# A change to a kernel

A Trainium2 kernel in raw Bass. Each change is traced through the code before it is run; then its result is given, and at the end why.

## The inputs

From the reference program:

~~~python
D_MODEL = 1024
BATCH = 1
SEQ = 256
DEPTH = 2
N_A = DEPTH // 2
N_B = DEPTH - N_A
HEAD_DIM = 64
MIX_WIDTH = D_MODEL
MEM_HEADS = 4
MEM_WIDTH = MEM_HEADS * HEAD_DIM
MEM_LEN = 256
CONV_CH = MIX_WIDTH - MEM_WIDTH
CONV_K = 3
NSA_HEADS = CONV_CH // HEAD_DIM
NSA_KV_GROUPS = 2
NSA_HPG = NSA_HEADS // NSA_KV_GROUPS
N_BRANCH = 3
NSA_Q_WIDTH = NSA_HEADS * HEAD_DIM
NSA_GATE_WIDTH = NSA_HEADS * N_BRANCH
CMP_LEN = 32
CMP_STRIDE = 16
CMP_HIDDEN = 256
SEL_BLOCK = 64
SEL_TOPK = 16
N_LOCAL_SEL = 2
WINDOW = 512
Q_BLOCK = 128
REL_BUCKETS = 32
REL_MAX_DIST = 1024
FF_DIM = 4 * D_MODEL
EPS = 1e-6
NEG = -1e30
FORCE_SCORE = 1e4
DEPTH_2 = 1
CHUNK = 64
NORM_EPS = 1e-6
RWKV_HEAD = 64
RWKV_WIDTH = D_MODEL
RWKV_HEADS = RWKV_WIDTH // RWKV_HEAD
DECAY_LORA = 64
AAA_LORA = 64
GATE_LORA = 128
RWKV_GN_EPS = 64e-5
RWKV_SPLITS = (RWKV_WIDTH, 2 * RWKV_WIDTH, 3 * RWKV_WIDTH, 3 * RWKV_WIDTH + DECAY_LORA, 3 * RWKV_WIDTH + DECAY_LORA + AAA_LORA)
SSD_WIDTH = 2 * D_MODEL
def setup_inputs(seed=0):
    out = dict(first_inputs(seed))
    for name, value in second_inputs(seed + 1).items():
        if name != "x":
            out[name + "_2"] = value
    return out
def setup_inputs(seed=0):
    import zlib
    import numpy as np
    out = dict(_drawn_inputs(seed))
    spreads = {}
    factors = {'b_q_gain': 5.214,
     'k_gain': 3.906,
     'mem_norm': 4.303,
     'mem_q_gain': 8.0,
     'mem_k_gain': 4.683,
     'b_gate_2': 3.558,
     'rwkv_w_decay_2': 4.713,
     'rwkv_k_k_2': 8.729,
     'rwkv_ln_g_2': 5.847,
     'rwkv_ln_b_2': 8.0,
     'ssd_norm_g_2': 3.428,
     'b_router_group_2': 38.469,
     'b_router_expert_2': 42.945,
     'cmp_pos': 2.811,
     'rwkv_r_k_2': 4.353,
     'ffn_norm_g_2': 4.361}
    for name, (base, spread) in spreads.items():
        noise = np.random.default_rng([zlib.crc32(name.encode()), seed]).standard_normal(out[name].shape)
        drawn = base * np.exp(spread * noise) if base else spread * noise
        out[name] = jnp.asarray(drawn.astype(out[name].dtype))
    for name, factor in factors.items():
        out[name] = (out[name] * factor).astype(out[name].dtype)
    return out
~~~

## The kernel

This version passes the check below. Parts that the changes do not touch are left out, as marked.

~~~python
from contextlib import ExitStack, contextmanager
import numpy as np
import concourse.bass as bass
from concourse import mybir
F32 = mybir.dt.float32
F32R = mybir.dt.float32r
BF16 = mybir.dt.bfloat16
I32 = mybir.dt.int32
ALU = mybir.AluOpType
ACT = mybir.ActivationFunctionType
AX = mybir.AxisListType
P = 128
S = 256
NT = S // P
D = 1024
KD = D // P
HD = 64
NEG = -1e30
EPS = 1e-6
CONV_CH = 768
NH = CONV_CH // HD
G = 2
HPG = NH // G
MW = 256
MH = MW // HD
M = 256
FF = 4096
NBK = 32
# ... lines 29 to 72 left out
    hot = np.zeros((P, 512))
# ... lines 74 to 90 left out
        self.eng, self.sem, self.n = eng, sem, 0
# ... lines 92 to 97 left out
    pe.matmul(dst, left[0], right[0], start=start, stop=False, skip_group_check=inside)
    pe.matmul(dst, left[0], right[1], start=False, stop=False, skip_group_check=inside)
    return pe.matmul(dst, left[1], right[0], start=False, stop=stop, skip_group_check=inside)
# ... lines 101 to 103 left out
        self.src = []
        self.need = {}
        self.done = {}
        self.issued = 0
    def count(self):
        loads = [0] * RING
        for n, src in enumerate(self.src):
# ... lines 111 to 114 left out
        _, kc, cols = self.src[n]
        return self.slots[:, n % RING, 0:kc * cols].rearrange("p (k c) -> p k c", k=kc)
    def arrived(self, pe, n):
        pe.wait_ge(self.sems[n % RING], self.need[n])
        return self.view(n)
    def load(self, sp, n):
        src, kc, cols = self.src[n]
        before = [u for u in range(n - RING, -1, -RING) if self.src[u] is not None][:1]
        if before and before[0] in self.done:
            sp.wait_ge(*self.done[before[0]])
        sp.dma_start(self.view(n), src).then_inc(self.sems[n % RING], 16)
    def prefetch(self, sp, end):
        while self.issued < min(end + RING, len(self.src)):
            if self.src[self.issued] is not None:
                self.load(sp, self.issued)
            self.issued += 1
def program(nc, a, out, at, dumps=()):
    with ExitStack() as ctx:
        seen = {}
        def sb(name, shape, dt=F32, on=None):
            seen[name] = seen.get(name, 0) + 1
            name = name if seen[name] == 1 else f"{name}_{seen[name]}"
            return (on or ctx).enter_context(nc.sbuf_tensor(name, shape, dt))
        used, cooling = [], []
        def sem(name):
            used.append(nc.alloc_semaphore(name=f"{name}_{len(seen)}_{len(used)}"))
            return used[-1]
# ... lines 142 to 150 left out
        def meeting():
            with nc.Block() as block:
                yield block
            end_stage()
        ps = ctx.enter_context(nc.psum_tensor("ps", [P, 8, 512], F32))
        slots = sb("weight_slots", [P, RING, KD * UC])
        n_const = max(e for _, e in at.values())
        const = sb("const", [P, n_const])
        x = sb("x", [P, NT, D])
        hT = sb("hT", [P, KD, S])
        def c_(name):
            lo, hi = at[name]
            return const[:, lo:hi]
        ident = c_("ident")
# ... lines 165 to 170 left out
                    def _(sp):
                        sp.dma_start(dd, t[tuple(slice(None) for _ in t.shape)]).then_inc(ds, 16)
                        sp.wait_ge(ds, 16)
        stream = Stream(slots, [ctx.enter_context(nc.semaphore(f"weights_landed_{s}")) for s in range(RING)])
        unit = {}
# ... lines 176 to 183 left out
        def columns(w, c0, c1, rows=D):
# ... lines 185 to 223 left out
        def stage(name, n_jobs, produce, consume, on_vector=lambda j: j % 2 == 0, uses=(), loads=()):
# ... lines 225 to 230 left out
            with meeting() as block:
# ... lines 232 to 248 left out
                def _(act):
                    chain = Chain(act, chain_a)
                    for j in range(n_jobs):
                        if not on_vector(j):
                            act.wait_ge(full, j + 1)
                            consume(act, j, bank(j), chain, False).then_inc(free_a, 1)
                @block.sync
                def _(sp):
                    for dst, src in loads:
                        sp.dma_start(dst, src).then_inc(loaded, 16)
                    if uses:
                        stream.prefetch(sp, max(dict(uses)) + 1)
# ... lines 261 to 267 stand in the diff
            followed = sem(name + "_followed")
            half_chunks = KD // 2
            n_banks = 8
            bank = lambda j: ps[:, j % n_banks]
            nth = lambda j: sum(on_vector(i) == on_vector(j) for i in range(j + 1))
# ... lines 273 to 276 left out
            for _, _, products in units:
                n_used += 1
                whole[1].append((used, n_used))
                done = [p[0] for p in products if p[6]]
# ... lines 281 to 284 left out
            with ExitStack() as on:
# ... lines 286 to 299 left out
                def programme(split_w, split_h, empty, later=None):
# ... lines 301 to 315 left out
                            for j in whole[0][n - 1] if n else ():
                                later(j)
                    if later:
# ... lines 319 to 324 stand in the diff
                            for half in range(2):
                                _, w = piece(2 * n + half)
                                for step, (job, kind, c0, width, t, first, last) in \
                                        [(s, p) for s in steps(2 * n + half) for p in products]:
                                    if job == products[0][0]:
                                        whole_piece = step.stop == half_chunks
                                        pe.wait_ge(w_lo, 2 * n + half + 2 if whole_piece else 1)
# ... lines 332 to 334 left out
                                    if half == 0 and first and job >= n_banks:
                                        b = job - n_banks
                                        pe.wait_ge(free_v if on_vector(b) else free_a, nth(b))
# ... lines 338 to 407 left out
        def token_products(u0, n_units, width=UC):
            return [(u0 + n, 0, [(n * NT + t, "token", 0, width, t, True, True) for t in range(NT)])
                    for n in range(n_units)]
        def copy(eng, vector, dst, src):
            return eng.tensor_copy(dst, src) if vector else eng.activation(dst, src, ACT.Copy)
        def feature_chunk(pe, u, c0, width, dst, src=None):
# ... lines 414 to 417 left out
        def token_tile(pe, u, c0, width, t, dst, src=None, first=True, last=True):
# ... lines 419 to 433 left out
        cols = sb("cols", [P, 3, P])
        col_at = {}
        n_loads = 0
        row_list = []
# ... lines 438 to 447 left out
        def col(name, i, n=1):
            tile, r = col_at[name]
            return cols[:, tile, r + i:r + i + n]
        gain_rows = [("q_gain", a["b_q_gain"], 64), ("k_gain", a["k_gain"], 192), ("mem_q_gain", a["mem_q_gain"], 128),
                     ("mem_k_gain", a["mem_k_gain"], 128), ("d_skip", a["ssd_d_2"], 32),
                     ("b_rg", a["b_router_group_2"], NG), ("b_re", a["b_router_expert_2"], NE)]
        ssd_cols = sb("ssd_cols", [SH, 4])
        gains = sb("gains", [P, sum(n for _, _, n in gain_rows)])
        g_at, r = {}, 0
        for name, _, n in gain_rows:
            g_at[name] = (r, n)
            r += n
        def everywhere(v, n, off=0):
            return bass.AP(v.tensor, v.offset + off, [[0, P], [1, n]])
        def gain(name, i=0, n=HD):
            lo = g_at[name][0] + i
            return gains[:, lo:lo + n]
        first = ctx.enter_context(ExitStack())
        acs_row = nc.dram_tensor("acs_row", [SH, S], F32, kind="Internal").ap()
        gate_row = nc.dram_tensor("gate_row", [NE, S], F32, kind="Internal").ap()
        dist_row = nc.dram_tensor("dist_row", [NH, 512], F32, kind="Internal").ap()
# ... lines 469 to 545 stand in the diff
                stat = sb(name + "_stat", [P, 2, NT], on=on)
                diag = sb(name + "_diag", [P, NT, P], on=on)
                squares, rooted, scale = sem(name + "_squares"), sem(name + "_rooted"), sem(name + "_scale")
                turned, led = sem(name + "_turned"), sem(name + "_led")
                in_parts = [o for o in outs if isinstance(o[2], list)]
                plain = [o for o in outs if not isinstance(o[2], list)]
                with meeting() as block:
                    @block.scalar
                    def _(act):
                        act.activation(squared[:, 0, :], src[:, 0, :], ACT.Square, scale=D ** -0.5,
                                       accum_out=stat[:, 0, 0:1]).then_inc(squares, 1)
# ... lines 557 to 601 left out
                        pool.tensor_tensor(stat[:, 1, :], stat[:, 0, :], c_("minus_half")[:, 0:NT], ALU.pow)\
                            .then_inc(rooted, 1)
                    @block.sync
                    def _(sp):
                        if sync:
                            sync(sp)
        def head_norm(name, items, copies=()):
            sums, means, added, roots, scale = (sem(f"{name}_{s}") for s in ("squares", "means", "added", "roots", "scale"))
            with meeting() as block:
                @block.scalar
                def _(act):
                    for dst, src, sq, st, g, k in items:
                        act.activation(sq, src, ACT.Square, scale=HD ** -0.5 / k).then_inc(sums, 1)
# ... lines 615 to 619 left out
                        half = c_("minus_half")[0:n_rows, 0:n_tiles * n_heads].rearrange("p (t h) -> p t h", h=n_heads)
# ... lines 621 to 624 left out
                def _(dve):
                    for n, (dst, src, sq, st, g, k) in enumerate(items):
                        dve.wait_ge(sums, n + 1)
                        dve.tensor_reduce(st[:, 0], sq, AX.X, ALU.add).then_inc(means, 1)
# ... lines 629 to 631 left out
                    for n, (dst, src, sq, st, g, k) in enumerate(items):
                        shape = list(src.shape)
                        dve.wait_ge(roots, n + 1)
                        dve.tensor_tensor(sq, src, st[:, 1].unsqueeze(3).broadcast_to(shape), ALU.mult)\
                            .then_inc(scale, 1)
                        dve.wait_ge(scale, at + 1)
                        for d in dst:
                            dve.tensor_tensor(d, sq, g.unsqueeze(1).unsqueeze(1).broadcast_to(shape), ALU.mult)
# ... lines 640 to 671 stand in the diff
                (sem(f"{name}_{s}") for s in ("scored", "added", "topped", "exped", "scaled", "turned", "taken",
                                              "given", "emptied", "chain"))
            emptied_before, given_after, added_after = [0] * (n + 1), [0] * (n + 1), [0] * (n + 1)
# ... lines 675 to 679 left out
            with ExitStack() as on:
# ... lines 681 to 700 left out
                with meeting() as block:
# ... lines 702 to 746 left out
                    def _(dve):
                        chain = Chain(dve, chain_sem)
                        def maxima(i):
# ... lines 750 to 769 left out
                            for parity in range(2):
                                for k in range(it["per"] // 2):
                                    lo = k * 2 * it["keys"]
                                    last = dve.tensor_tensor(
# ... lines 774 to 779 left out
                            dve.tensor_reduce(segments(top, i), packed(i).rearrange("p (s c) -> p s c", c=it["keys"]),
                                              AX.X, ALU.max, negate=True).then_inc(topped, 1)
# ... lines 782 to 861 left out
            def consume(eng, j, bank, chain, vector):
                half, t = divmod(j, NT)
                dst = x[:, t, half * UC:(half + 1) * UC]
                return eng.tensor_tensor(dst, dst, bank, ALU.add)
            split_stage(name, token_products(u0, 2), consume, src, on_vector=lambda j: True, depth=2)
        def turn_into(name, src, chunks, dst, dst0=0, scale=None):
            def produce(pe, j, bank):
                for t in range(NT):
                    mm = pe.transpose(bank[:, t * P:(t + 1) * P], src[:, t, j * P:(j + 1) * P], ident)
                return mm
# ... lines 872 to 878 left out
        def turn_into_pair(name, src, chunks, pair, scale=None):
# ... lines 880 to 890 left out
                def _(act):
                    for c in range(chunks):
                        act.wait_ge(turned, c + 1)
                        act.activation(pair[0][:, c, :], ps[:, c % 8, 0:S], ACT.Copy, scale=scale(c) if scale else 1.0)\
                            .then_inc(led, 1)
# ... lines 896 to 906 left out
        def mlp(layer, h_pair):
# ... lines 908 to 921 left out
            with ExitStack() as on:
# ... lines 923 to 933 left out
                with meeting() as block:
# ... lines 935 to 1026 left out
                    def _(sp):
                        stream.prefetch(sp, u0)
                        with sp.Fori(0, trips - 1) as i:
                            for n in range(RING):
                                sp.wait_ge(w_lo, i * (body * pieces) + 2 * (n + 1))
                                sp.dma_start(stream.view(u0 + n), (up_v, down_v)[n % 2][i + 1, n // 2])\
                                    .then_inc(stream.sems[n], 16)
                        for n in range(RING):
# ... lines 1035 to 1079 stand in the diff
                qn = sb("mq_n", [P, NT, MW], on=on)
                sq = sb("mq_sq", [P, NT, MW], on=on)
                st = sb("mq_st", [P, 2, NT, MH], on=on)
                head_norm(f"mq{layer}", [([heads(qn)], heads(q), heads(sq), st,
                                          gain("mem_q_gain", layer * HD), HD ** -0.5)])
                turn_into(f"mq_turn{layer}", qn, MW // P, qT)
        def memory_item(layer, t, qT, chunk0, empty):
            rows = lambda parity: slice(parity * HD, (parity + 1) * HD)
            return dict(
                kind="mem", t=t, per=2, keys=M, factors=[], taker="scalar",
                scores=[(a_, k * M, M, qT[rows(a_), k, t * P:(t + 1) * P], mem_kT[rows(a_), layer, k, :])
                        for k in range(2) for a_ in range(2)],
                values=[(chunk0 + k, a_, mem_v[:, layer, kt, (2 * k + a_) * HD:(2 * k + a_ + 1) * HD],
# ... lines 1093 to 1103 stand in the diff
                v={b: sb(f"{b}_v", [P, NT, G * HD], on=on) for b in ("s", "w")},
                kcT=sb("c_kT", [P, G, NC], on=on), vc=sb("c_v", [P, G, 4, HD], on=on))
        def shared_kv(sh, hkv):
            with ExitStack() as on2:
                kv = sb("kv_rest", [P, NT, 4 * G * HD], on=on2)
                pair = sb("cmp_pairs", [P, 2, G, S], on=on2)
                flat = sb("cmp_flat", [P, 2, CMP_L // 2, G * NC], on=on2)
                u0 = unit["kv"]
                def produce(pe, j, bank):
# ... lines 1113 to 1157 left out
                def turn(pe, j, bank):
                    for k in range(2):
                        mm = pe.transpose(bank[:, k * P:k * P + G * NC], hidden[:, j, k * P:(k + 1) * P],
                                          ident[0:G * NC, 0:G * NC])
                    return mm
# ... lines 1163 to 1218 left out
                cat = sb("cat", [P, KD, S], on=on)
# ... lines 1220 to 1245 left out
                mqT = sb("mq_T", [P, MW // P, S], on=on)
# ... lines 1247 to 1339 left out
                    def _(act):
                        for n in range(CH):
                            act.wait_ge(turned, n + 1)
                            act.activation(pair[0][:, :, n * CT:(n + 1) * CT],
                                           ps[:, n].rearrange("p (c s) -> p c s", c=RC), ACT.Copy).then_inc(led, 1)
# ... lines 1345 to 1588 left out
                def _(pe):
                    for n, (g, p, s) in enumerate(order):
                        if s >= 0:
                            pe.wait_ge(taken, n - 1)
                            products(pe, g, p, s).then_inc(made, 1)
# ... lines 1594 to 1946 left out
                    def _(act):
                        for t in range(NT):
                            for g in range(SG):
                                act.activation(junk[:, t, g * GW:(g + 1) * GW], u_out[:, t, g * GW:(g + 1) * GW],
                                               ACT.Square, accum_out=st[:, 0, t, g:g + 1]).then_inc(sums, 1)
# ... lines 1952 to 1960 left out
                    def _(pool):
                        for t in range(NT):
                            pool.wait_ge(scaled, t + 1)
                            pool.tensor_tensor(st[:, 1, t], st[:, 0, t], c_("minus_half")[:, 0:SG], ALU.pow).then_inc(rooted, 1)
        def project(name, u0, src, dst, parts=1, pair=None, depth=3, loads=()):
# ... lines 1966 to 1997 left out
            def load(sp):
                for lo, w in ((0, a["w_router_group_2"][0]), (NG, a["w_router_expert_2"][0])):
                    n = w.shape[1]
                    sp.dma_start(wr[:, :, lo:lo + n], w.rearrange("(k p) c -> p k c", p=P)).then_inc(landed, 16)
                sp.dma_start(row[:, :], everywhere(a["ffn_norm_g_2"], D)).then_inc(landed, 16)
# ... lines 2003 to 2021 left out
                def produce(pe, j, bank):
                    for k in range(KD):
                        mm = pe.matmul(bank[:, 0:NR], hT[:, k, j * P:(j + 1) * P], wr[:, k, :], start=(k == 0),
                                       stop=(k == KD - 1))
                    return mm
# ... lines 2027 to 2029 left out
                    def _(pe):
                        for t in range(NT):
                            produce(pe, t, ps[:, t]).then_inc(summed, 1)
# ... lines 2033 to 2060 left out
                    def _(act):
                        act.wait_ge(asked, 1)
                        act.activation(t4[:, :, :], t4[:, :, :], ACT.Exp).then_inc(acted, 1)
                        act.wait_ge(asked, 2)
                        act.activation(pr[:, :, :], pr[:, :, :], ACT.Exp).then_inc(acted, 1)
# ... lines 2066 to 2156 left out
                    def _(sp):
                        sp.wait_ge(taken, 1)
                        sp.dma_start(gate_row, rows[:, :]).then_inc(stored, 16)
                        sp.wait_ge(stored, 16)
# ... lines 2161 to 2163 left out
            def load(sp):
                for s in range(RING):
                    src, kc, _ = stream.src[unit["moe"] + RING + s]
                    sp.dma_start(more[:, s, :].rearrange("p (k c) -> p k c", k=kc), src).then_inc(landed_more[s], 16)
# ... lines 2168 to 2205 left out
                def arrived(pe, i, n):
                    s = n % n_slots
                    first = stream.need[u0 + s] if s < RING else 16
                    pe.wait_ge(landed(n), i * (16 * per_trip) + (16 * (n // n_slots) + first))
                    return view(n)
# ... lines 2211 to 2464 left out
        def final_norm():
            with ExitStack() as on:
# ... lines 2467 to 2472 left out
                with meeting() as block:
# ... lines 2474 to 2481 left out
                    def _(act):
                        act.activation(sq[:, 0, :], x[:, 0, :], ACT.Square, scale=D ** -0.5, accum_out=st[:, 0, 0:1])\
                            .then_inc(sums, 1)
                    @block.vector
                    def _(dve):
                        dve.scalar_tensor_tensor(sq[:, 1, :], x[:, 1, :], 1.0 / D, x[:, 1, :], ALU.mult, ALU.mult,
                                                 accum_out=st[:, 0, 1:2]).then_inc(sums, 1)
                        dve.wait_ge(rooted, 1)
                        dve.wait_ge(landed, 16)
                        for t in range(NT):
                            dve.scalar_tensor_tensor(y[:, t, :], x[:, t, :], st[:, 1, t:t + 1], row[:, :],
                                                     ALU.mult, ALU.mult).then_inc(done, 1)
                    @block.gpsimd
                    def _(pool):
                        pool.wait_ge(sums, NT)
                        pool.tensor_scalar(st[:, 0, :], st[:, 0, :], EPS, None, ALU.add).then_inc(sums, 1)
                        pool.wait_ge(sums, NT + 1)
                        pool.tensor_tensor(st[:, 1, :], st[:, 0, :], c_("minus_half")[:, 0:NT], ALU.pow).then_inc(rooted, 1)
        def block_mlp(layer):
            with ExitStack() as on:
                h_pair = [sb("mlp_h_" + part, [P, KD, S], F32R, on=on) for part in ("hi", "lo")]
# ... lines 2503 to 2519 stand in the diff
            with ExitStack() as on2:
                hkv = sb("hkv", [P, KD, S], on=on2)
                norm("n2", x, [("kv_norm", 0, hkv), ("mix_norm", KD, hT)])
# ... lines 2523 to 2573 left out
    const, at = constants()
# ... lines 2575 to 2582 left out
~~~

## The check

Each version is built for the chip and then run in the instruction-level simulator with its race detector on. The run must end, and the outputs must be finite and agree with the reference within bounds. A version can fail by a data race, a semaphore race, a deadlock, NaN or inf, wrong values, a read of memory that it has not written, or a refusal by the build. The simulator fills memory that was never written with NaN and refuses most reads of bytes that still belong to an earlier tile.

## Change 1, to the kernel above

~~~diff
--- before.py
+++ after.py
@@ -261,7 +261,7 @@
                     if loads:
                         sp.wait_ge(loaded, 16 * len(loads))
         def split_stage(name, units, consume, src, pair=None, depth=3, on_vector=lambda j: j % 2 == 0, loads=(),
-                        act_then=None, dve_then=None):
+                        act_then=None, dve_then=None, on_pool=None):
             full, used, free_v, free_a = (sem(f"{name}_{s}") for s in ("full", "used", "free_v", "free_a"))
             w_hi, w_lo, h_hi, h_lo = (sem(f"{name}_{s}") for s in ("w_hi", "w_lo", "h_hi", "h_lo"))
             chain_v, chain_a, loaded = sem(name + "_chain_v"), sem(name + "_chain_a"), sem(name + "_loaded")
@@ -319,6 +319,10 @@
                         for j in whole[0][-1]:
                             later(j)
                 with meeting() as block:
+                    if on_pool:
+                        @block.gpsimd
+                        def _(pool):
+                            on_pool(pool, free_v, nth)
                     @block.tensor
                     def _(pe):
                         for n, (u, first_chunk, products) in enumerate(units):
@@ -469,77 +473,206 @@
         cmp2 = sb("cmp_w2", [P, 2, 2, HD], on=first)
         mem_kT = sb("mem_kT", [P, 2, MW // P, M], on=first)
         mem_v = sb("mem_v", [P, 2, M // P, MW], on=first)
-        x_landed = ctx.enter_context(nc.semaphore("x_landed"))
         bias_out = ctx.enter_context(nc.semaphore("bias_row_out"))
-        def late_loads():
+        rows_landed = ctx.enter_context(nc.semaphore("rows_landed"))
+        def opening(mem, rows, table, hb, kn, kv, sq, st):
+            squared, diag, stat = sb("open_squared", [P, NT, D], on=opened), \
+                sb("open_diag", [P, 2, NT, P], on=opened), sb("open_stat", [P, 2, 2, NT], on=opened)
+            cleared, tabled, const_in, mem_in, x_in, first_rows, small_in, table_in = \
+                (sem("open_" + s) for s in ("cleared", "tabled", "const_in", "mem_in", "x_in", "first_rows", "small_in",
+                                            "table_in"))
+            squares, added, rooted, scale = (sem("open_" + s) for s in ("squares", "added", "rooted", "scale"))
+            rows_turned, cols_out, bias_made, mem_turned, memT_v, memT_a, x_turned, xT_v, xT_a = \
+                (sem("open_" + s) for s in ("rows_turned", "cols_out", "bias_made", "mem_turned", "memT_v", "memT_a",
+                                            "x_turned", "xT_v", "xT_a"))
+            full, kv_v, kv_a, k_squares, k_sums, k_added, k_roots, k_scaled, k_made, k_turned = \
+                (sem("open_" + s) for s in ("full", "kv_v", "kv_a", "k_squares", "k_sums", "k_added", "k_roots",
+                                            "k_scaled", "k_made", "k_turned"))
+            u0 = unit["mem_kv"]
+            on_sp = [r for r in row_list if r[0] == 0]
+            on_pool = [r for r in row_list if r[0]]
+            x_banks = [4, 5, 6, 7, 0, 1, 2, 3]
+            keys = lambda l: kv[:, l, :, 0:MW]
             with meeting() as block:
-                @block.sync
-                def _(sp):
-                    sp.wait_ge(x_landed, 16)
-                    sp.wait_ge(bias_out, 16)
-        def setup(mem, rows, table, hb):
-            landed = sem("setup_landed")
-            turned, taken, cleared = sem("setup_turned"), sem("setup_taken"), sem("setup_cleared")
-            n = 0
-            with meeting() as block:
-                n_rows = len(row_list)
-                on_sp, on_pool = row_list[:n_rows // 2], row_list[n_rows // 2:]
-                n += 2 + len(on_sp)
-                rows_landed = ctx.enter_context(nc.semaphore("setup_rows_landed"))
                 @block.gpsimd
                 def _(pool):
                     pool.memset(rows[:, :, :], 0.0).then_inc(cleared, 1)
                     pool.wait_ge(cleared, 1)
-                    for tile, r, k, src in on_pool:
-                        pool.dma_start(rows[r:r + k, tile, :], src).then_inc(rows_landed, 16)
-                    pool.wait_ge(taken, 1)
+                    for tile, r, n, src in on_pool:
+                        pool.dma_start(rows[r:r + n, tile, :], src).then_inc(rows_landed, 16)
+                    pool.wait_ge(const_in, 16)
+                    for i in range(2):
+                        pool.wait_ge(squares, NT * (i + 1))
+                        pool.tensor_scalar(stat[:, i, 0, :], stat[:, i, 0, :], EPS, None, ALU.add).then_inc(added, 1)
+                        pool.wait_ge(added, i + 1)
+                        pool.tensor_tensor(stat[:, i, 1, :], stat[:, i, 0, :], c_("minus_half")[:, 0:NT], ALU.pow)\
+                            .then_inc(rooted, 1)
+                    pool.wait_ge(bias_made, 1)
                     pool.dma_start(dist_row, hb[0:NH, :]).then_inc(bias_out, 16)
+                    half = c_("minus_half")[:, 0:NT * MH].rearrange("p (t h) -> p t h", h=MH)
+                    for l in range(2):
+                        pool.wait_ge(k_sums, l + 1)
+                        pool.tensor_scalar(st[:, l, 0], st[:, l, 0], EPS, None, ALU.add).then_inc(k_added, 1)
+                        pool.wait_ge(k_added, l + 1)
+                        pool.tensor_tensor(st[:, l, 1], st[:, l, 0], half, ALU.pow).then_inc(k_roots, 1)
                 @block.sync
                 def _(sp):
-                    for dst, src in [(mem[:, :, :], a["mem"][0].rearrange("(t p) d -> p t d", p=P)),
-                                     (const[:, :], a["const"])]:
-                        sp.dma_start(dst, src).then_inc(landed, 16)
+                    sp.dma_start(mem[:, :, :], a["mem"][0].rearrange("(t p) d -> p t d", p=P)).then_inc(mem_in, 16)
+                    sp.dma_start(const[:, :], a["const"]).then_inc(const_in, 16)
                     sp.wait_ge(cleared, 1)
-                    for tile, r, k, src in on_sp:
-                        sp.dma_start(rows[r:r + k, tile, :], src).then_inc(landed, 16)
-                    stream.load(sp, 0)
-                    stream.load(sp, 1)
-                    stream.issued = 2
-                    sp.dma_start(x[:, :, :], a["x"][0].rearrange("(t p) d -> p t d", p=P)).then_inc(x_landed, 16)
+                    for tile, r, n, src in on_sp:
+                        sp.dma_start(rows[r:r + n, tile, :], src).then_inc(first_rows, 16)
+                    sp.dma_start(x[:, :, :], a["x"][0].rearrange("(t p) d -> p t d", p=P)).then_inc(x_in, 16)
+                    for l in range(2):
+                        stream.done[u0 + l] = (full, NT * (l + 1))
+                    stream.prefetch(sp, u0 + 2)
+                    sp.wait_ge(small_in, 16 * (len(gain_rows) + 3))
+                    sp.wait_ge(bias_out, 16)
                 @block.scalar
                 def _(act):
-                    nonlocal n
-                    for name, v, k in gain_rows:
+                    act.wait_ge(tabled, 1)
+                    act.dma_start(table[0:NBK, :], a["rel_bias"]).then_inc(table_in, 16)
+                    for name, v, n in gain_rows:
                         lo = g_at[name][0]
-                        act.dma_start(gains[:, lo:lo + k], everywhere(v, k)).then_inc(landed, 16)
-                        n += 1
+                        act.dma_start(gains[:, lo:lo + n], everywhere(v, n)).then_inc(small_in, 16)
                     for i, v in enumerate((a["ssd_dt_bias_2"], a["ssd_a_log_2"])):
                         act.dma_start(ssd_cols[:, i:i + 1], bass.AP(v.tensor, v.offset, [[1, SH], [1, 1]]))\
-                            .then_inc(landed, 16)
-                        n += 1
+                            .then_inc(small_in, 16)
                     act.dma_start(cmp2[:, :, :, :], a["cmp_w2"].rearrange("i (k p) d -> p i k d", p=P))\
-                        .then_inc(landed, 16)
-                    act.wait_ge(cleared, 2)
-                    act.dma_start(table[0:NBK, :], a["rel_bias"]).then_inc(landed, 16)
-                    n += 2
+                        .then_inc(small_in, 16)
+                    act.wait_ge(mem_in, 16)
+                    act.activation(squared[:, 0, :], mem[:, 0, :], ACT.Square, scale=D ** -0.5,
+                                   accum_out=stat[:, 0, 0, 0:1]).then_inc(squares, 1)
+                    act.wait_ge(cols_out, 1)
+                    for c in range(1, KD, 2):
+                        act.wait_ge(mem_turned, c + 1)
+                        act.activation(hT[:, c, :], ps[:, c, 0:S], ACT.Copy, scale=col("mem_norm", c)).then_inc(memT_a, 1)
+                    act.wait_ge(x_in, 16)
+                    act.activation(squared[:, 0, :], x[:, 0, :], ACT.Square, scale=D ** -0.5,
+                                   accum_out=stat[:, 1, 0, 0:1]).then_inc(squares, 1)
+                    for l in range(2):
+                        act.wait_ge(full, NT * l + 2)
+                        act.activation(kv[:, l, 1, :], ps[:, NT * l + 1], ACT.Copy).then_inc(kv_a, 1)
+                        act.wait_ge(kv_a, l + 1)
+                        act.wait_ge(kv_v, l + 1)
+                        act.activation(sq[:, l], keys(l), ACT.Square, scale=HD ** -0.5).then_inc(k_squares, 1)
+                    for c in range(1, KD, 2):
+                        act.wait_ge(x_turned, c + 1)
+                        act.activation(hT[:, c, :], ps[:, x_banks[c], 0:S], ACT.Copy, scale=col("mix_norm", c))\
+                            .then_inc(xT_a, 1)
+                    act.wait_ge(k_turned, 2)
+                    act.activation(mem_kT[:, 0, 1, :], ps[:, 5, 0:M], ACT.Copy)
+                @block.vector
+                def _(dve):
+                    dve.memset(table[:, :], NEG).then_inc(tabled, 1)
+                    def diagonal(i):
+                        dve.wait_ge(rooted, i + 1)
+                        for t in range(NT):
+                            dve.tensor_scalar(diag[:, i, t, :], ident, stat[:, i, 1, t:t + 1], None, ALU.mult)\
+                                .then_inc(scale, 1)
+                    def square(i, src):
+                        dve.scalar_tensor_tensor(squared[:, 1, :], src[:, 1, :], 1.0 / D, src[:, 1, :],
+                                                 ALU.mult, ALU.mult, accum_out=stat[:, i, 0, 1:2]).then_inc(squares, 1)
+                    def take_columns(i, bank, c0):
+                        dve.wait_ge(rows_turned, i + 1)
+                        dve.tensor_copy(cols[:, i, :], ps[:, bank, c0:c0 + P]).then_inc(cols_out, 1)
+                    def key_sums(l):
+                        dve.wait_ge(k_squares, l + 1)
+                        dve.tensor_reduce(st[:, l, 0], heads(sq[:, l]), AX.X, ALU.add).then_inc(k_sums, 1)
+                    def key_norm(l):
+                        dve.wait_ge(k_roots, l + 1)
+                        shape = [P, NT, MH, HD]
+                        dve.tensor_tensor(heads(sq[:, l]), heads(keys(l)), st[:, l, 1].unsqueeze(3).broadcast_to(shape),
+                                          ALU.mult).then_inc(k_scaled, 1)
+                        dve.wait_ge(k_scaled, l + 1)
+                        g = gain("mem_k_gain", l * HD).unsqueeze(1).unsqueeze(1).broadcast_to(shape)
+                        dve.tensor_tensor(heads(kn[:, l]), heads(sq[:, l]), g, ALU.mult).then_inc(k_made, 1)
+                    def take_kv(l):
+                        dve.wait_ge(full, NT * l + 1)
+                        dve.tensor_copy(kv[:, l, 0, :], ps[:, NT * l]).then_inc(kv_v, 1)
+                    dve.wait_ge(mem_in, 16)
+                    square(0, mem)
+                    dve.wait_ge(const_in, 16)
+                    diagonal(0)
+                    take_columns(0, 7, S)
+                    for c in range(0, KD, 2):
+                        dve.wait_ge(mem_turned, c + 1)
+                        if c == 0:
+                            dve.wait_ge(cols_out, 1)
+                        dve.tensor_scalar(hT[:, c, :], ps[:, c, 0:S], col("mem_norm", c), None, ALU.mult)\
+                            .then_inc(memT_v, 1)
+                    dve.wait_ge(x_in, 16)
+                    square(1, x)
+                    diagonal(1)
+                    take_kv(0)
+                    for i in (1, 2):
+                        take_columns(i, 3 + i, 0)
+                    dve.wait_ge(rows_turned, 4)
+                    dve.tensor_copy(hb[0:NH, :], ps[0:NH, 6]).then_inc(bias_made, 1)
+                    dve.wait_ge(small_in, 16 * (len(gain_rows) + 3))
+                    key_sums(0)
+                    dve.wait_ge(kv_a, 1)
+                    dve.tensor_copy(mem_v[:, 0], kv[:, 0, :, MW:])
+                    key_norm(0)
+                    take_kv(1)
+                    key_sums(1)
+                    for c in range(0, KD, 2):
+                        dve.wait_ge(x_turned, c + 1)
+                        dve.tensor_scalar(hT[:, c, :], ps[:, x_banks[c], 0:S], col("mix_norm", c), None, ALU.mult)\
+                            .then_inc(xT_v, 1)
+                    dve.wait_ge(k_turned, 1)
+                    dve.tensor_copy(mem_kT[:, 0, 0, :], ps[:, 4, 0:M])
+                    key_norm(1)
+                    dve.wait_ge(kv_a, 2)
+                    dve.tensor_copy(mem_v[:, 1], kv[:, 1, :, MW:])
                 @block.tensor
                 def _(pe):
-                    pe.wait_ge(cleared, 2)
-                    pe.wait_ge(landed, 16 * n)
+                    def turn_rows(i, bank, c0):
+                        pe.transpose(ps[:, bank, c0:c0 + P], rows[:, i, :], ident).then_inc(rows_turned, 1)
+                    def project_memory(j):
+                        l, t = divmod(j, NT)
+                        if t == 0:
+                            stream.arrived(pe, u0 + l)
+                        token_tile(pe, u0 + l, 0, 2 * MW, t, ps[:, j]).then_inc(full, 1)
+                    pe.wait_ge(const_in, 16)
+                    pe.wait_ge(first_rows, 16 * len(on_sp))
+                    turn_rows(0, 7, S)
+                    for c in range(KD):
+                        for t in range(NT):
+                            if c == 0:
+                                pe.wait_ge(scale, t + 1)
+                            mm = pe.matmul(ps[:, c, t * P:(t + 1) * P], mem[:, t, c * P:(c + 1) * P], diag[:, 0, t, :],
+                                           start=True, stop=True)
+                        mm.then_inc(mem_turned, 1)
+                    pe.wait_ge(memT_v, KD // 2)
+                    pe.wait_ge(memT_a, KD // 2)
+                    project_memory(0)
                     pe.wait_ge(rows_landed, 16 * len(on_pool))
-                    pe.matmul(ps[0:NH, 3, :], table[0:NBK + 1, :], c_("hot")[0:NBK + 1, :],
-                              start=True, stop=True).then_inc(turned, 1)
-                    for i in range(3):
-                        pe.transpose(ps[:, i, 0:P], rows[:, i, :], ident).then_inc(turned, 1)
-                @block.vector
-                def _(dve):
-                    dve.wait_ge(cleared, 1)
-                    dve.memset(table[:, :], NEG).then_inc(cleared, 1)
-                    dve.wait_ge(turned, 1)
-                    dve.tensor_copy(hb[0:NH, :], ps[0:NH, 3, :]).then_inc(taken, 1)
-                    dve.wait_ge(turned, 4)
-                    for i in range(3):
-                        dve.tensor_copy(cols[:, i, :], ps[:, i, 0:P]).then_inc(taken, 1)
+                    turn_rows(1, 4, 0)
+                    turn_rows(2, 5, 0)
+                    pe.wait_ge(table_in, 16)
+                    pe.matmul(ps[0:NH, 6, :], table[0:NBK + 1, :], c_("hot")[0:NBK + 1, :],
+                              start=True, stop=True).then_inc(rows_turned, 1)
+                    for j in range(1, 2 * NT):
+                        project_memory(j)
+                    pe.wait_ge(cols_out, 3)
+                    pe.wait_ge(bias_made, 1)
+                    for c in range(KD):
+                        if c >= 4:
+                            pe.wait_ge((kv_v, kv_a)[c % 2], (c - 4) // 2 + 1)
+                        for t in range(NT):
+                            if c == 0:
+                                pe.wait_ge(scale, NT + t + 1)
+                            mm = pe.matmul(ps[:, x_banks[c], t * P:(t + 1) * P], x[:, t, c * P:(c + 1) * P],
+                                           diag[:, 1, t, :], start=True, stop=True)
+                        mm.then_inc(x_turned, 1)
+                    pe.wait_ge(k_made, 1)
+                    for pair in range(MW // P):
+                        pe.wait_ge((xT_v, xT_a)[pair], 1)
+                        for t in range(NT):
+                            mm = pe.transpose(ps[:, 4 + pair, t * P:(t + 1) * P], kn[:, 0, t, pair * P:(pair + 1) * P],
+                                              ident)
+                        mm.then_inc(k_turned, 1)
         def norm(name, src, outs, scaled=None, sync=None):
             with ExitStack() as on:
                 squared = sb(name + "_squared", [P, NT, D], on=on)
@@ -640,32 +773,6 @@
                         at += 1
         def heads(v):
             return v.rearrange("p t (h d) -> p t h d", d=HD)
-        def memory(memT):
-            with ExitStack() as on:
-                kv = sb("mem_kv", [P, 2, NT, 2 * MW], on=on)
-                kn = sb("mem_kn", [P, 2, NT, MW], on=on)
-                sq = sb("mem_sq", [P, 2, NT, MW], on=on)
-                st = sb("mem_st", [P, 2, 2, NT, MH], on=on)
-                def produce(pe, j, bank):
-                    layer, t = divmod(j, NT)
-                    u = unit["mem_kv"] + layer
-                    if t == 0:
-                        stream.arrived(pe, u)
-                    return token_tile(pe, u, 0, 2 * MW, t, bank, src=memT)
-                def consume(eng, j, bank, chain, vector):
-                    return copy(eng, vector, kv[:, j // NT, j % NT, :], bank)
-                stage("mem_kv", 2 * NT, produce, consume,
-                      uses={unit["mem_kv"] + l: l * NT + 1 for l in range(2)})
-                head_norm("mem_k", [([heads(kn[:, l])], heads(kv[:, l, :, 0:MW]), heads(sq[:, l]), st[:, l],
-                                     gain("mem_k_gain", l * HD), 1.0) for l in range(2)],
-                          copies=[(mem_v[:, l], kv[:, l, :, MW:]) for l in range(2)])
-                def turn(pe, j, bank):
-                    layer, pair = divmod(j, MW // P)
-                    for t in range(NT):
-                        mm = pe.transpose(bank[:, t * P:(t + 1) * P], kn[:, layer, t, pair * P:(pair + 1) * P], ident)
-                    return mm
-                stage("mem_turn", 2 * MW // P, turn,
-                      lambda eng, j, bank, chain, vector: copy(eng, vector, mem_kT[:, j // 2, j % 2, :], bank[:, 0:M]))
         def attention(name, items, cat, cT=None):
             n = len(items)
             scored, added, topped, exped, scaled, turned, taken, given, emptied, chain_sem = \
@@ -1035,45 +1142,69 @@
                             stream.done[u0 + n_units - RING + n] = (w_lo, (trips - 1) * body * pieces + 2 * (n + 1))
                         stream.issued = u0 + n_units
                         stream.prefetch(sp, u0 + n_units)
-        def conv_layer():
+        def conv_layer(kn):
             with ExitStack() as on:
                 z = sb("conv_z", [P, 3 * CONV_CH // P, S], on=on)
-                q = sb("conv_q", [P, NT, MW], on=on)
+                q, qn, sq = (sb("conv_" + s, [P, NT, MW], on=on) for s in ("q", "qn", "qsq"))
+                st = sb("conv_qst", [P, 2, NT, MH], on=on)
                 nconv = CONV_CH // P
                 cat = sb("cat", [P, KD, S], on=on)
                 u0 = unit["a_in"]
                 n_fm = 3 * nconv
-                products = [(j, "feature", (j % 4) * P, P, None, True, True) for j in range(n_fm)]
-                products += [(n_fm + t, "token", 2 * P, MW, t, True, True) for t in range(NT)]
+                q_job = n_fm - nconv // 3
+                gb, gc, gu = (z[:, i * nconv:(i + 1) * nconv, :] for i in range(3))
+                q_added, q_roots = sem("conv_q_added"), sem("conv_q_roots")
+                products = [(j, "feature", (j % 4) * P, P, None, True, True) for j in range(q_job)]
+                products += [(q_job + t, "token", 2 * P, MW, t, True, True) for t in range(NT)]
+                products += [(j + NT, "feature", (j % 4) * P, P, None, True, True) for j in range(q_job, n_fm)]
                 units = [(u0 + n, 0, products[4 * n:4 * n + 4]) for n in range(5)]
+                def convolve(dve, c, bank, chain):
+                    chain(dve.tensor_tensor(gc[:, c, :], gc[:, c, :], bank[:, 0:S], ALU.mult))
+                    chain(dve.tensor_scalar(gu[:, c, :], gc[:, c, :], col("conv_w", 2 * nconv + c), None, ALU.mult))
+                    for tap in (1, 0):
+                        back = 2 - tap
+                        chain(dve.scalar_tensor_tensor(gu[:, c, back:], gc[:, c, 0:S - back],
+                                                       col("conv_w", tap * nconv + c), gu[:, c, back:],
+                                                       ALU.mult, ALU.add))
+                    return dve.tensor_tensor(cat[:, c, :], gb[:, c, :], gu[:, c, :], ALU.mult)
+                def query_norm(dve, t, chain):
+                    dve.wait_ge(q_roots, t + 1)
+                    shape = [P, MH, HD]
+                    chain(dve.tensor_tensor(heads(sq)[:, t], heads(q)[:, t],
+                                            st[:, 1, t].unsqueeze(2).broadcast_to(shape), ALU.mult))
+                    g = gain("mem_q_gain").unsqueeze(1).broadcast_to(shape)
+                    return dve.tensor_tensor(heads(qn)[:, t], heads(sq)[:, t], g, ALU.mult)
                 def consume(eng, j, bank, chain, vector):
-                    dst = z[:, j, :] if j < n_fm else q[:, j - n_fm, :]
-                    return copy(eng, vector, dst, bank[:, 0:S])
-                split_stage("a_in", units, consume, hT)
-                conv_step = sem("conv_step")
-                with meeting() as block:
-                    @block.vector
-                    def _(dve):
-                        n = 0
-                        gb, gc, gu = (z[:, i * nconv:(i + 1) * nconv, :] for i in range(3))
-                        dve.tensor_tensor(gc, gc, gu, ALU.mult).then_inc(conv_step, 1)
-                        n += 1
-                        dve.wait_ge(conv_step, n)
-                        for c in range(nconv):
-                            dve.tensor_scalar(gu[:, c, :], gc[:, c, :], col("conv_w", 2 * nconv + c), None, ALU.mult)\
-                                .then_inc(conv_step, 1)
-                        n += nconv
-                        dve.wait_ge(conv_step, n)
-                        for tap in (1, 0):
-                            back = 2 - tap
-                            for c in range(nconv):
-                                dve.scalar_tensor_tensor(gu[:, c, back:], gc[:, c, 0:S - back],
-                                                         col("conv_w", tap * nconv + c), gu[:, c, back:],
-                                                         ALU.mult, ALU.add).then_inc(conv_step, 1)
-                            n += nconv
-                            dve.wait_ge(conv_step, n)
-                        dve.tensor_tensor(cat[:, 0:nconv, :], gb, gu, ALU.mult)
-                memory_attention(0, q, cat, nconv)
+                    if q_job <= j < q_job + NT:
+                        t = j - q_job
+                        chain(eng.tensor_copy(q[:, t, :], bank[:, 0:MW]))
+                        chain(eng.tensor_tensor(sq[:, t, :], q[:, t, :], q[:, t, :], ALU.mult))
+                        return eng.tensor_reduce(st[:, 0, t], heads(sq)[:, t], AX.X, ALU.add)
+                    c = j if j < q_job else j - NT
+                    if c < 2 * nconv:
+                        return copy(eng, vector, z[:, c, :], bank[:, 0:S])
+                    if c >= q_job:
+                        chain(query_norm(eng, c - q_job, chain))
+                    return convolve(eng, c - 2 * nconv, bank, chain)
+                def query_roots(pool, taken, nth):
+                    for t in range(NT):
+                        pool.wait_ge(taken, nth(q_job + t))
+                        pool.tensor_scalar(st[:, 0, t], st[:, 0, t], 1.0, EPS * HD, ALU.mult, ALU.add)\
+                            .then_inc(q_added, 1)
+                        pool.wait_ge(q_added, t + 1)
+                        pool.tensor_tensor(st[:, 1, t], st[:, 0, t], c_("minus_half")[:, 0:MH], ALU.pow)\
+                            .then_inc(q_roots, 1)
+                split_stage("a_in", units, consume, hT, on_vector=lambda j: j >= nconv, on_pool=query_roots)
+                qT = sb("mq_T", [P, MW // P, S], on=on)
+                def turn(pe, j, bank):
+                    of, pair = divmod(j, MW // P)
+                    for t in range(NT):
+                        src = (qn[:, t], kn[:, 1, t])[of]
+                        mm = pe.transpose(bank[:, t * P:(t + 1) * P], src[:, pair * P:(pair + 1) * P], ident)
+                    return mm
+                stage("mem_turns", 2 * MW // P, turn, lambda eng, j, bank, chain, vector:
+                      copy(eng, vector, (qT[:, j] if j < 2 else mem_kT[:, 1, j - 2]), bank[:, 0:S]))
+                attention("mem_attn0", [memory_item(0, t, qT, nconv, [(1, 2, 4)]) for t in range(NT)], cat)
                 add_projection("out0", unit["out0"], cat)
         def memory_queries(layer, q, qT):
             with ExitStack() as on:
@@ -1093,11 +1224,6 @@
                          ("p", a_ * 4 + k * 2 + kt), kt == 0, kt == NT - 1)
                         for k in range(2) for kt in range(NT) for a_ in range(2)],
                 empty=empty)
-        def memory_attention(layer, q, cat, chunk0):
-            with ExitStack() as on:
-                qT = sb("mq_T", [P, MW // P, S], on=on)
-                memory_queries(layer, q, qT)
-                attention(f"mem_attn{layer}", [memory_item(layer, t, qT, chunk0, [(1, 2, 4)]) for t in range(NT)], cat)
         def shared_buffers(on):
             return dict(
                 kT=sb("sw_kT", [P, G, 2, S], on=on),
@@ -2503,17 +2629,13 @@
                 norm(f"mlp{layer}_norm", x, [("mlp_norm", layer * KD, h_pair)])
                 mlp(layer, h_pair)
         with ExitStack() as on:
-            mem = sb("mem", [P, NT, D], on=on)
-            hb = sb("dist_rows", [NH, 512], on=on)
-            with ExitStack() as on2:
-                rows = sb("rows", [P, 3, P], on=on2)
-                table = sb("table", [NBK + 1, NH], on=on2)
-                setup(mem, rows, table, hb)
-            norm("mem", mem, [("mem_norm", 0, hT)])
-            memory(hT)
-        late_loads()
-        norm("n0", x, [("mix_norm", 0, hT)])
-        conv_layer()
+            kn = sb("mem_kn", [P, 2, NT, MW], on=on)
+            with ExitStack() as opened:
+                opening(sb("mem", [P, NT, D], on=opened), sb("rows", [P, 3, P], on=opened),
+                        sb("table", [NBK + 1, NH], on=opened), sb("dist_rows", [NH, 512], on=opened), kn,
+                        sb("mem_kv", [P, 2, NT, 2 * MW], on=opened), sb("mem_sq", [P, 2, NT, MW], on=opened),
+                        sb("mem_st", [P, 2, 2, NT, MH], on=opened))
+            conv_layer(kn)
         block_mlp(0)
         with ExitStack() as on:
             sh = shared_buffers(on)
~~~

### Trace

1. Hunks in order.
   - `split_stage` gains `on_pool` and a `@block.gpsimd` body given `free_v` and `nth`.
   - `late_loads` and `setup` become one block, `opening`: buffers `squared`, `diag`, `stat`, `kv`, `kn`, `sq`, `st`; all eight PSUM banks; 31 semaphores plus `rows_landed` and `bias_out`.
   - `memory` goes; its work moves into `opening`, and the layer 1 key turn moves into `conv_layer`.
   - `conv_layer(kn)` reorders jobs, fuses the convolution and query norm into `consume`, and merges the turns.
   - `memory_attention` goes. The top level allocates `kn` outside `opened`.

2. Input waits. Removed: `x_landed` 16, `bias_out` 16, and `landed` for everything. Now ACT and DVE wait `x_in` before squaring x, and PE reaches x through `scale` 3 and 4, which follow both squares. SP still waits `bias_out`. `small_in` carries 7 gain rows, 2 `ssd_cols` and 1 `cmp2`: 10 DMAs against `len(gain_rows) + 3` = 10. DVE waits for 160 before using a gain. `table` is set to NEG by DVE (`tabled`), then ACT's DMA overwrites rows 0..31, and PE waits `table_in`. `rows` is cleared before either DMA queue fills it (`cleared`), and PE waits for all of `first_rows` or `rows_landed` before the matching turns.

3. Is `squares` ambiguous? Pool waits 2, then 4. ACT's x square sits behind `mem_turned`, hence behind `scale` and `rooted` 1; DVE's x square sits behind `diagonal(0)`, which waits `rooted` 1. Neither x increment can stand in for a mem increment. The same chain orders the second writes to `squared[:, 0]` and `squared[:, 1]`.

4. Do the columns arrive before use? DVE waits `cols_out` 1 at c = 0, and ACT waits it before its odd chunks. Later `mix_norm` reads follow `x_turned`, and PE issues those matmuls only after `cols_out` 3. Which tile holds `mem_norm` is in omitted lines, so tile 0 cannot be confirmed.

5. Bank 7. `turn_rows(0, 7, S)` writes columns 256..383, and DVE reads them in `take_columns(0, 7, S)`. PE's c = 7 matmuls write columns 0..255 of that bank. Does a line make them wait for the copy? PE waits only `scale` 1 and 2 in this loop; DVE issues the copy right after the second scale. No semaphore orders copy and matmul. The bytes are disjoint, and `start=True` clears bits, not data. The Trainium skill's PSUM page does treat simultaneous TensorE and VectorE access to one bank and quadrant as a collision even at disjoint columns, so this stays open. In time, seven chunks of two fp32 matmuls to banks 0..6 stand between the second scale and bank 7, against one 128-column DVE copy. Overlap is improbable, though not excluded.

6. Remaining bank reuse. PE waits `memT_v` 4 and `memT_a` 4, so banks 0..7 are drained. Projections j = 0..3 take banks 0..3; row turns and bias take 4, 5, 6. PE then waits `cols_out` 3 and `bias_made`. x chunks 0..3 take 4..7; c = 4 waits `kv_v` 1 (bank 0), c = 5 `kv_a` 1 (bank 1), c = 6 `kv_v` 2, c = 7 `kv_a` 2. These are exactly the readers of banks 0..3. Key pairs go to banks 4 and 5 after `xT_v` 1 and `xT_a` 1, their first drains.

7. hT is overwritten with x while projections read it? Writers wait `x_turned`, signalled by matmuls issued after all four projections; the tensor engine page says matmuls complete in program order. That closes it.

8. Key path. DVE reads `kv[:, 0, 0]` it wrote itself: it first waits `k_squares` 1, and ACT signalled that after `kv_v` 1. Layer 1 repeats this at 2. ACT waits `kv_a` on its own copy before squaring. `key_norm` overwrites `sq` after `k_roots`, which follows `k_sums`.

9. Can `opening` hang? DVE needs in turn `rooted` 2, `full` 1, `rows_turned` 4, `k_squares` 1, `k_roots` 1, `full` 3. PE issues all projections before it needs `cols_out` 3; pool reaches `k_sums` after `bias_made`, which DVE supplies earlier. PE's `k_made` 1 precedes `take_kv(1)` in DVE's stream. SP may stop on `full` 2 or 4 in `prefetch`, but x, mem and rows have been issued by then. No cycle.

10. `conv_layer` numbers: nconv = 6, `q_job` = 16. Jobs 0..15 are features, 16 and 17 tokens, 18 and 19 features 16 and 17 at columns 0 and P. Unit 4 keeps its old column layout. `nth(16)` = 11, the count of vector jobs 6..16, and `nth(17)` = 12, so pool's waits match the reductions. Job 18 waits `q_roots` 1, and pool needs nothing later than job 16. Pool touches only SBUF.

11. Convolution operands. Job 12 on DVE reads `gb[:, 0]`, written by ACT at job 0. PE's jobs 8..13 waited `free_a` 1..6 for bank reuse, before job 12's `full`, so every gb chunk has landed. For gc, half 0 of jobs 14 and 15 waits `free_v` 1 and 2 before half 1 of job 12. That covers gc 0 and 1 (jobs 6 and 7). Later gc chunks come from DVE instructions issued before job 12's chained ones, whose completions DVE has waited for; VectorE is strict FIFO. `gu` is first written inside `convolve`, before its taps.

12. Values and shapes. The old query scale had k = HD^-0.5, so squares were unscaled; sum plus 64·EPS to the -1/2 gives rms^-1 / 8, as before. Operands are [P, 4, 64], [P, 4] and [P, 256]. `mem_turns` sends jobs 0 and 1 to `qT`, 2 and 3 to `mem_kT[:, 1]`; `kn` outlives `opened`.

13. Whether `split_stage` already has a gpsimd body is in omitted lines. The buffers held during `opening` take about 40 KB; the total cannot be formed.

14. Weighing: values, counts and progress hold. The riskiest access is bank 7, where bytes are disjoint and fourteen matmuls make a collision unlikely, but no wait orders the pair. The forecast is a pass, with a bank conflict the main alternative.

Verdict before the run: it passes the check (chance of passing: 62 in 100).

### Result

The version failed with a data race.

~~~text
PsumBankConflict: PSUM bank conflict (core 0): PE WRITE(ps) and the earlier DVE READ(ps) both use PSUM bank 7, partitions 0-31, and nothing orders them: the earlier instruction is DVE instruction #5 and engine PE is only synchronized with DVE instructions through #4.
Prior Instruction I-163 : DVE TensorCopy wait:S[open_rows_turned_21_12]>=1 out=[dt.float32@cols_set:[[384, 128], [1, 128]]] in=[dt.float32@ps_set+3840:[[4096, 128], [1, 128]]]  update:S[open_cols_out_21_13]++1
Current Instruction I-236 :  PE Matmult out=[dt.float32@ps_set+3584:[[4096, 128], [1, 128]]] in=[dt.float32@open_diag_set:[[512, 128], [1, 128]], dt.float32@mem_set+896:[[2048, 128], [1, 128]]] start_tensor_calc=True stop_tensor_calc=True tile_size=(128, 128) tile_position=(0, 0) 
~~~

## Trying a fix

Step 5 found this fault: DVE instruction #5 is `take_columns(0, 7, S)`, and PE's `scale` wait reaches only #4, the second `diagonal(0)`. I-236 is the c = 7 matmul in bank 7. PE must wait for `cols_out` 1 there; other printed bank reuses have waits.

~~~diff
--- before.py
+++ after.py
@@ -642,4 +642,6 @@
                             if c == 0:
                                 pe.wait_ge(scale, t + 1)
+                            if c == KD - 1 and t == 0:
+                                pe.wait_ge(cols_out, 1)
                             mm = pe.matmul(ps[:, c, t * P:(t + 1) * P], mem[:, t, c * P:(c + 1) * P], diag[:, 0, t, :],
                                            start=True, stop=True)
~~~

Before its first c = 7 matmul PE now waits for the copy out of bank 7. The copy needs only `rows_turned` 1, issued before the loop, and `rooted` 1, so no cycle forms; the later `cols_out` increments come after further PE work. Space and counts are unchanged. The main risk is a second fault hidden behind this one, in the rest of `opening` or in the fused `conv_layer`, whose printed waits recount correctly. Chance of passing: 80 in 100.

The patched version passed the check.

The run confirms that the wait before the c = 7 products is enough for this check; the patched version was not run on a chip. It cures the fault and gives up only a possible overlap of those products with the column copy. Waiting before the loop would also order them, but would hold all eight chunks. The forecast's list leaves out that DVE also waits for `mem_in` and `const_in` before that copy; `rooted` 1 already follows both, so the conclusion that no cycle forms stands.

## Why change 1 failed

The deciding rule is the message's and the Trainium skill's PSUM page's: accesses by two engines are guarded by bank and quadrant, not by address. A wait on an earlier DVE instruction does not cover a later one.

Before the change, `setup` turned the rows and copied the columns in one `meeting()`, and `norm("mem", ...)` ran afterwards in another, so the two uses never shared a block.

On a chip, an overlap raises a hardware error and can spoil the read. Whether these two would overlap is not run.

The trace in hindsight. Step 5 found the pair and the absence of a wait, then left it open with "Overlap is improbable, though not excluded." Step 14 turned that into a pass because "fourteen matmuls make a collision unlikely". The assumption was that distance in time could stand in for order. The distance was also overcounted in step 5 and step 14: the first product of chunk 0 waits only for `scale` 1, so thirteen matmuls, not fourteen, are held behind the second scale. The check runs with a race detector, and the message complains that "nothing orders them", so the finding already decided the case.

The printed code showed it: in the failing version PE first waits on `cols_out` at `pe.wait_ge(cols_out, 3)`, after the bank 7 products. The waits on `cols_out` 1 in ACT and DVE do not hold PE before those products.

Step 14's word "hold" for the counts was right as far as recounted: 31 semaphores, 10 small loads, `nth(16)` = 11. The patched version leaves those as they were and passes.

To carry over. When a change packs a second use into a spare part of a PSUM bank, find what orders each cross-engine pair on that bank and quadrant: a wait on the earlier access or on a later compute instruction or drain of its engine, directly or through other engines, or a barrier such as the end of a `meeting()`. Disjoint columns or many instructions in between do not replace that order.
